# A change to a kernel

A Trainium2 kernel in raw Bass. Each change is traced through the code before it is run; then its result is given, and at the end why.

## The inputs

From the reference program:

~~~python
D_MODEL = 1024
BATCH = 1
SEQ = 512
DEPTH = 2
CHUNK = 64
Q_BLOCK = 128
N_MIXERS = 2
SB_HEADS = 16
SB_HEAD_DIM = D_MODEL // SB_HEADS
DIFF_HEADS = 8
DIFF_HEAD_DIM = D_MODEL // (2 * DIFF_HEADS)
DIFF_V_DIM = 2 * DIFF_HEAD_DIM
ROPE_THETA = 500000.0
ROT_DIM = DIFF_HEAD_DIM // 4
D_FF = -(-8 * D_MODEL // (3 * 256)) * 256
EPS = 1e-6
NEG_INF = -1e30
N_SB = (DEPTH + 1) // 2
N_DIFF = DEPTH // 2
DEPTH_2 = 1
NORM_EPS = 1e-6
POOL_WINDOWS = (2, 4, 8, 16)
POOL_GROUPS = 4
POOL_WIDTH = D_MODEL // 2
POOL_GROUP_DIM = POOL_WIDTH // POOL_GROUPS
ATTN_HEADS = 8
ATTN_HEAD_DIM = 64
ATTN_WIDTH = ATTN_HEADS * ATTN_HEAD_DIM
SSD_HEAD_DIM = 64
SSD_WIDTH = D_MODEL
SSD_HEADS = SSD_WIDTH // SSD_HEAD_DIM
SSD_GROUPS = 2
SSD_STATE = 128
SSD_CONV = 4
SSD_CHUNK = 128
SSD_CONV_CH = SSD_WIDTH + 2 * SSD_GROUPS * SSD_STATE
N_BRANCH = 3
FFN_DIM = 2816
FFN_CONV = 3
IN_TOTAL = sum(IN_SPLITS)
_drawn_inputs = setup_inputs
def setup_inputs(seed=0):
    out = dict(first_inputs(seed))
    for name, value in second_inputs(seed + 1).items():
        if name != "x":
            out[name + "_2"] = value
    return out
def setup_inputs(seed=0):
    import zlib
    import numpy as np
    out = dict(_drawn_inputs(seed))
    spreads = {}
    factors = {'q_norm': 4.804,
     'k_norm': 4.826,
     'lambda_k1': 175.104,
     'lambda_q2': 6.997,
     'lambda_k2': 8.0,
     'sub_norm': 4.884,
     'norm_mix_2': 4.574,
     'ssd_conv_b_2': 6.147,
     'ssd_norm_2': 23.5,
     'norm_ffn_2': 6.045,
     'ffn_conv_b_2': 6.19,
     'norm_final_2': 25.535,
     'lambda_q1': 64.0,
     'ssd_d_2': 64.0,
     'pool_scale_2': 2.715}
    for name, (base, spread) in spreads.items():
        noise = np.random.default_rng([zlib.crc32(name.encode()), seed]).standard_normal(out[name].shape)
        drawn = base * np.exp(spread * noise) if base else spread * noise
        out[name] = jnp.asarray(drawn.astype(out[name].dtype))
    for name, factor in factors.items():
        out[name] = (out[name] * factor).astype(out[name].dtype)
    return out
~~~

## The kernel

This version passes the check below. Parts that the changes do not touch are left out, as marked.

~~~python
import numpy as np
import concourse.bass as bass
from concourse import mybir
from contextlib import ExitStack
P = 128
SEQ = 512
DM = 1024
KT = DM // P
DFF = 2816
FT = DFF // P
NB = SEQ // P
HIDE = -float(2 ** 100)
EPS = 1e-6
LAM_INIT = 0.8 - 0.6 * float(np.exp(-0.3 * 1))
PI = 3.1415925
TWO_PI = (6.28125, 0.0019350051879882812, 3.0198673e-07)
# ... lines 17 to 23 stand in the diff
T_HALF_PI = T_EPS + 1
T_EXACT = T_HALF_PI + 1
T_COLS = T_EXACT + len(EXACT) * P
POOL_WINDOWS = (2, 4, 8, 16)
X_Q, X_F, X_Z, X_XS = 512, 2048, 2056, 3080
X_BC = X_XS + DM
X_DT, X_GATE = 4616, 4632
BC_TILES = (0, 2, 1, 3)
def shape_tables():
    k, q = np.arange(P)[:, None], np.arange(P)[None, :]
    t = {
        "ident": k == q,
        "neg_from": -1.0 * (k >= q),
        "neg_ones": -np.ones((P, P)),
        "ones": np.ones((P, P)),
# ... lines 39 to 45 stand in the diff
    }
    out = np.zeros((P, T_COLS), np.float32)
    for n, name in enumerate(TABLES):
        out[:, n * P:(n + 1) * P] = t[name]
    for n, name in enumerate(EXACT):
        out[:, T_EXACT + n * P:T_EXACT + (n + 1) * P] = t[name]
    for g, w in enumerate(POOL_WINDOWS):
        out[:, T_RC + 16 * g:T_RC + 16 * g + 16] = 1.0 / np.minimum(np.arange(16) + 1, w)
    inv = (np.float32(500000.0) ** (-np.arange(0, 16, 2, dtype=np.float32) / np.float32(16))).astype(np.float32)
    lane = np.arange(P) % 64
    out[:, T_FREQ] = np.where(lane < 16, inv[lane % 8], 0.0)
    out[:, T_EPS] = EPS
    out[:, T_HALF_PI] = np.pi / 2
    return out
R_ANORM, R_FNORM, R_MNORM, R_FNORM2, R_FINAL = 0, 16, 32, 40, 48
R_PSCALE, R_SCW, R_SCB, R_SNORM = 56, 60, 108, 120
R_FCW, R_FCB, R_QN, R_KN, R_SUB = 128, 260, 304, 305, 306
R_ALL = 307
class At:
    def __init__(self, first, reg=None, step=0):
# ... lines 66 to 84 left out
        self.eng, self.sem, self.start, self.n = eng, sem, start, 0
# ... lines 86 to 100 left out
def three_blocks(nc, tables, x, positions, attn_norm, w_in, w_out, q_norm, k_norm, lambda_q1, lambda_k1,
# ... lines 102 to 116 left out
    with ctx:
        def sem(name):
            return ctx.enter_context(nc.semaphore(name))
# ... lines 120 to 131 left out
        exact = fixed("exact", [P, len(EXACT) * P], f32r)
# ... lines 133 to 145 left out
            def new(name, shape, dt=f32):
                t = nc.alloc_sbuf_tensor_at(name, shape, dt, offset=at[0])
                at[0] += 4 * int(np.prod(shape[1:])) + 31 & ~31
                assert at[0] <= nc.sbuf_usable_end, (name, at[0], nc.sbuf_usable_end)
                return t
            return new
        new = place(0)
# ... lines 153 to 155 left out
        exact_in = new("exact_in", [P, len(EXACT) * P])
        lam_in, lam_prod, lam_sum = new("lam_in", [P, 4, 64]), new("lam_prod", [P, 2, 64]), new("lam_sum", [P, 2])
        new = place(0)
# ... lines 159 to 172 left out
        new = place(mix0)
# ... lines 174 to 179 left out
        new = place(0)
# ... lines 181 to 183 left out
        new = place(48 * 1024)
        y_raw = new("y_raw", [P, KT, SEQ])
        new = place(64 * 1024)
        pad = [new(f"pad{s}", [P, 16 + SEQ]) for s in range(3)]
        pdev, pout = new("pdev", [P, SEQ]), new("pout", [P, SEQ])
        new = place(64 * 1024)
# ... lines 190 to 196 left out
        new = place(64 * 1024)
# ... lines 198 to 201 left out
        Bt = [new(f"Bt{g}", [P, NB, P]) for g in range(2)]
        CB = [new(f"CB{g}", [P, SEQ]) for g in range(2)]
        z_raw, y_t, y_sq = new("z_raw", [P, SEQ]), new("y_t", [P, SEQ]), new("y_sq", [P, SEQ])
        E = [new(f"E{a}", [P, SEQ]) for a in range(2)]
        L = [new(f"L{a}", [P, SEQ]) for a in range(2)]
        CE = [new(f"CE{a}", [P, SEQ]) for a in range(2)]
        state = new("state", [P, 3, P])
        new = place(32 * 1024)
        xs = [new(f"xs{s}", [P, SEQ]) for s in range(2)]
        zs = [new(f"zs{s}", [P, SEQ]) for s in range(2)]
        xd = [new(f"xd{s}", [P, NB, P]) for s in range(2)]
        xdd = [new(f"xdd{s}", [P, NB, P]) for s in range(2)]
        new = place(91 * 1024)
        fd_z, fd_l = new("fd_z", [48, SEQ]), new("fd_l", [48, SEQ])
        fd_0, fd_c = new("fd_0", [48, SEQ]), new("fd_c", [48, SEQ])
        new = place(99 * 1024)
        fprob += [new(f"fprob{s}", [P, SEQ]) for s in (2, 3)]
        new = place(103 * 1024)
        grs = [new(f"grs{g}", [P, SEQ]) for g in range(2)]
# ... lines 221 to 226 stand in the diff
        g_sig = [new("g_sig0", [P, SEQ])]
        new = place(107 * 1024)
        g_sig.append(new("g_sig1", [P, SEQ]))
        m_sum = new("m_sum", [P, SEQ])
        new = place(64 * 1024)
        fin = new("fin", [P, KT, SEQ])
        out_tok = new("out_tok", [P, NB, DM])
        new = place(96 * 1024)
        cpad = [new(f"cpad{s}", [P, 2 + SEQ]) for s in range(2)]
        cout = [new(f"cout{s}", [P, SEQ]) for s in range(2)]
        new = place(0)
        gu_hi = new("gu_hi", [P, FT, SEQ], f32r)
        gu_lo = new("gu_lo", [P, FT, SEQ], f32r)
        gate = new("gate", [P, SEQ])
        gate_s = new("gate_s", [P, SEQ])
        up = new("up", [P, SEQ])
        gu = new("gu", [P, SEQ])
        lin = [ctx.enter_context(nc.psum_tensor(f"lin{s}", [P, SEQ], f32)) for s in range(2)]
        S = [ctx.enter_context(nc.psum_tensor(f"S{s}", [P, SEQ], f32)) for s in range(4)]
        ob = ctx.enter_context(nc.psum_tensor("ob", [P, SEQ], f32))
        misc = ctx.enter_context(nc.psum_tensor("misc", [P, SEQ], f32))
# ... lines 248 to 250 left out
        def table_r(name):
            n = EXACT.index(name)
            return exact[:, n * P:(n + 1) * P]
# ... lines 254 to 262 left out
        vec_tr, vec_ready = sem("vec_tr"), sem("vec_ready")
        x_tr = sem("x_tr")
        sq_ready, sq_sums = sem("sq_ready"), sem("sq_sums")
        x_sq = sem("x_sq")
        ss_done = sem("ss_done")
        rs_ready = sem("rs_ready")
        resid = sem("resid")
        stored = sem("stored")
        sp_turn = sem("sp_turn")
        sb_z, sb_soft_t, sb_soft, sb_exp_in = sem("sb_z"), sem("sb_soft_t"), sem("sb_soft"), sem("sb_exp_in")
        sb_w, sb_pv, sb_vtr, sb_vt, sb_o = sem("sb_w"), sem("sb_pv"), sem("sb_vtr"), sem("sb_vt"), sem("sb_o")
        df_z, df_max, df_p, df_mix = sem("df_z"), sem("df_max"), sem("df_p"), sem("df_mix")
        df_tr, df_copied, df_pv, df_vtr, df_vt = sem("df_tr"), sem("df_copied"), sem("df_pv"), sem("df_vtr"), sem("df_vt")
        df_sq, df_sum, df_rs, df_rot, df_qk = sem("df_sq"), sem("df_sum"), sem("df_rs"), sem("df_rot"), sem("df_qk")
        df_osq, df_osum, df_ors, df_o = sem("df_osq"), sem("df_osum"), sem("df_ors"), sem("df_o")
        pl_0, pl_step, pl_mix = sem("pl_0"), sem("pl_step"), sem("pl_mix")
        fd_in = sem("fd_in")
        fd_soft, fd_step, fd_dec, fd_tr, fd_kept = sem("fd_soft"), sem("fd_step"), sem("fd_dec"), sem("fd_tr"), sem("fd_kept")
        fx_z, fx_max, fx_p, fx_n, fx_tr = sem("fx_z"), sem("fx_max"), sem("fx_p"), sem("fx_n"), sem("fx_tr")
        fx_copied, fx_pv, fx_o, fx_vtr, fx_vt = sem("fx_copied"), sem("fx_pv"), sem("fx_o"), sem("fx_vtr"), sem("fx_vt")
# ... lines 283 to 289 stand in the diff
        prep, prep_act = sem("prep"), sem("prep_act")
        ff_silu, ff_step = sem("ff_silu"), sem("ff_step")
        block = ctx.enter_context(nc.Block())
        def kview(w):
            return w.rearrange("(k p) n -> p k n", p=P)
        @block.sync
        def _(sp):
            N_SETUP = [0]
            def setup(dst, src, to=setup_in):
                sp.dma_start(dst, src).then_inc(to, 16)
                N_SETUP[0] += 1
            def load(u, w, col, kt0=0, kts=KT):
                sp.wait_ge(lo_ready, u.of(1, 1))
                if kts == 4:
                    sp.sem_inc(sp_turn, 1)
                sp.dma_start(raw[u.slot][:, 0:kts, :], kview(w)[:, kt0:kt0 + kts, bass.ds(col, P)])\
                  .then_inc(raw_in[u.slot], 16)
            sp.dma_start(tab[:, :], tables[:, 0:T_EXACT]).then_inc(tab_in, 16)
            sp.dma_start(rows[0][R_ANORM:R_ANORM + 16, :], attn_norm.rearrange("l (k p) -> (l k) p", p=P)).then_inc(tab_in, 16)
            for c, x_c in enumerate(x_in):
                k = slice(2 * P * c, 2 * P * c + 2 * P)
# ... lines 311 to 332 left out
            for n, v in enumerate((lambda_q1, lambda_k1, lambda_q2, lambda_k2)):
# ... lines 334 to 340 left out
            def qkv(layer, pairs, w, u0, cols):
                def one(n, last=None, loaded=0):
                    for j, c in enumerate(cols[loaded:], loaded):
# ... lines 344 to 368 left out
            if until == 3:
# ... lines 370 to 382 left out
                def merge_tile(f, last=None):
                    for b, (w, kts) in enumerate(((p_pool_2, 4), (p_attn_2, 4), (p_ssd_2, KT))):
# ... lines 385 to 412 left out
        def _(act):
# ... lines 414 to 424 left out
            def token_scale(n, u=None):
# ... lines 426 to 429 left out
                act.activation(rsB[:, :], misc[:, :], ACT.Ln, scale=1.0 / DM, bias=eps_col).then_inc(rs_ready, 1)
                act.wait_ge(rs_ready, 2 * n + 1)
                act.activation(rsB[:, :], rsB[:, :], ACT.Exp, scale=-0.5).then_inc(rs_ready, 1)
            def rotary_and_exps():
# ... lines 434 to 437 left out
                act.activation(cosT[:, :], whole[:, :], ACT.Sin, scale=-1.0, bias=tab[:, T_HALF_PI:T_HALF_PI + 1])\
# ... lines 439 to 441 left out
                act.activation(lam_sum[:, :], lam_sum[:, :], ACT.Exp).then_inc(prep_act, 1)
                act.activation(cols[32:48, C_A:C_A + 1], cols[32:48, C_A:C_A + 1], ACT.Exp).then_inc(prep_act, 1)
            def stick_breaking(u0):
                def head(n, a):
                    H = n.scale(2) + a
                    for idx, j in enumerate((3, 2, 1, 0)):
                        t = soft_t[:, OFF[j]:OFF[j] + SPAN[j]]
                        act.wait_ge(sb_z, H.of(4, idx + 1))
                        act.activation(t, S[j][:, 0:SPAN[j]], ACT.Abs).then_inc(sb_soft_t, 1)
                        act.wait_ge(sb_soft_t, H.of(12, 3 * idx + 1))
                        act.activation(t, t, ACT.Exp, scale=-1.0).then_inc(sb_soft_t, 1)
                        act.wait_ge(sb_soft_t, H.of(12, 3 * idx + 2))
                        act.activation(t, t, ACT.Ln, bias=1.0).then_inc(sb_soft_t, 1)
                def weights(n, a):
                    H = n.scale(2) + a
                    act.wait_ge(sb_pv, H.of(1, 1))
                    for idx, j in enumerate((0, 1, 2, 3)):
                        act.wait_ge(sb_exp_in, H.of(4, idx + 1))
                        act.activation(wgt[:, OFF[j]:OFF[j] + SPAN[j]], S[j][:, 0:SPAN[j]], ACT.Exp).then_inc(sb_w, 1)
# ... lines 461 to 476 left out
            def differential(u0, v0):
                def exps(n, i):
                    N = P * (i + 1)
                    act.wait_ge(df_max, n.of(12, 3 * i + 3))
                    for m in range(2):
                        act.activation(prob[i % 2][m][:, 0:N], S[2 * (i % 2) + m][:, 0:N], ACT.Exp,
                                       bias=dmax[:, i % 2, m:m + 1], accum_out=dsum[:, i % 2, m:m + 1]).then_inc(df_p, 1)
# ... lines 484 to 486 left out
                def qk_scale(n, j):
                    act.wait_ge(df_sum, n.of(2, j + 1))
                    act.activation(q_rs[:, :], (ob, S[0])[j][:, :], ACT.Ln, scale=1.0 / 64, bias=eps_col).then_inc(df_rs, 1)
                    act.wait_ge(df_rs, n.of(4, 2 * j + 1))
                    act.activation(q_rs[:, :], q_rs[:, :], ACT.Exp, scale=-0.5).then_inc(df_rs, 1)
                def out_norm(n):
# ... lines 493 to 495 left out
                    act.activation(o_rs[:, :], ob[:, :], ACT.Ln, scale=1.0 / P, bias=eps_col).then_inc(df_ors, 1)
                    act.wait_ge(df_ors, n.of(2, 2))
                    act.activation(o_rs[:, :], o_rs[:, :], ACT.Exp, scale=-0.5).then_inc(df_ors, 1)
# ... lines 499 to 540 left out
            def forget_and_dt():
# ... lines 542 to 544 left out
                act.activation(fd_l[:, :], fd_z[:, :], ACT.Abs).then_inc(fd_soft, 1)
                act.wait_ge(fd_soft, 1)
                act.activation(fd_l[:, :], fd_l[:, :], ACT.Exp, scale=-1.0).then_inc(fd_soft, 1)
                act.wait_ge(fd_soft, 2)
                act.activation(fd_l[:, :], fd_l[:, :], ACT.Ln, bias=1.0).then_inc(fd_soft, 1)
                hi(At(U_FOX + 2))
                act.wait_ge(fd_step, FD_SUMS)
                for c in range(NB):
                    act.activation(fd_l[32:48, P * c:P * c + P], fd_c[32:48, P * c:P * c + P], ACT.Exp, scale=-1.0,
                                   bias=fd_c[32:48, P * c + P - 1:P * c + P]).then_inc(fd_dec, 1)
            def forgetting():
                def exps(H, i):
                    N = P * (i + 1)
                    act.wait_ge(fx_max, 8 * H + 2 * i + 2)
                    act.activation(fprob[i][:, 0:N], S[i][:, 0:N], ACT.Exp, bias=fmax[:, i:i + 1],
# ... lines 560 to 577 left out
                    act.activation((Bf, CT[0], Bf, CT[1])[t][:, :], conv[:, :], ACT.Silu).then_inc(cv_silu, 1)
            def ssd():
                def silu_x(n):
                    act.wait_ge(cv_step, 16 + 4 * n + 4)
                    act.activation(xs[n % 2][:, :], conv[:, :], ACT.Silu).then_inc(cv_silu, 1)
                def silu_z(n):
                    act.wait_ge(evac, V_SSD + 2 * n + 2 + CREDIT)
                    act.activation(zs[n % 2][:, :], z_raw[:, :], ACT.Silu).then_inc(sd_z, 1)
                def group_scale(g):
                    act.wait_ge(sd_gs, 4 * g + 4)
                    act.activation(grs[g][:, :], S[3][:, :], ACT.Ln, scale=1.0 / 512, bias=eps_col).then_inc(sd_grs, 1)
                    act.wait_ge(sd_grs, 2 * g + 1)
                    act.activation(grs[g][:, :], grs[g][:, :], ACT.Exp, scale=-0.5).then_inc(sd_grs, 1)
                hi(At(U_SSD + 1))
                silu_x(0)
                hi(At(U_SSD + 2))
                silu_z(0)
                for n in range(KT):
                    hi(At(U_SSD + 2 * n + 3))
# ... lines 597 to 607 stand in the diff
                    if n < KT - 1:
                        silu_z(n + 1)
                    act.wait_ge(sd_out, 2 * n + 2)
                    act.wait_ge(sd_gs, n)
                    act.activation(y_sq[:, :], y_raw[:, n, :], ACT.Square).then_inc(sd_sq, 1)
                group_scale(1)
            def merge():
                def one(f, last, first=False):
                    for b in range(3):
                        if not (first and b == 0):
                            hi(f.scale(6) + (U_MRG + 2 * b + 1))
                            hi(f.scale(6) + (U_MRG + 2 * b + 2))
                        act.wait_ge(evac, f.of(6, V_MRG + 2 * b + 1 + CREDIT))
                        act.activation(g_sig[b % 2][:, :], g_raw[b % 2][:, :], ACT.Sigmoid).then_inc(mg_sig, 1)
                one(At(0), False, True)
                one(At(1), False)
                by_two(act, KT, one, 2)
            def conv_swiglu(u0):
                def one(f, last, first=False):
# ... lines 627 to 662 left out
            if until == 3:
# ... lines 664 to 678 left out
                for f in range(KT):
                    act.wait_ge(fin_tr, f + 1)
                    act.activation(out_tok[:, :, P * f:P * f + P], S[f % 4][:, :].rearrange("p (b c) -> p b c", b=NB),
                                   ACT.Copy).then_inc(fin_out, 1)
        @block.vector
        def _(dve):
# ... lines 685 to 713 left out
            def stick_breaking(u0, v0):
# ... lines 715 to 720 left out
                def values(n):
                    dve.wait_ge(sb_vtr, n.of(1, 1))
                    dve.tensor_copy(vt[n.slot][:, :, :], misc[:, :].rearrange("p (b c) -> p b c", b=NB))\
                       .then_inc(sb_vt, 1)
                def softplus(n, a):
                    H = n.scale(2) + a
                    s = Steps(dve, sb_soft, H.scale(12))
                    for idx, j in enumerate((3, 2, 1, 0)):
                        blk = slice(OFF[j], OFF[j] + SPAN[j])
                        dve.wait_ge(sb_soft_t, H.of(12, 3 * idx + 3))
                        s.did(dve.scalar_tensor_tensor(soft[:, blk], S[j][:, 0:SPAN[j]], 0.0, soft_t[:, blk], ALU.max, ALU.add))
# ... lines 732 to 759 left out
            def differential(u0, v0):
                def maxima(n, i):
                    s = Steps(dve, df_max, n.scale(12) + 3 * i)
                    dve.wait_ge(df_z, n.of(4, i + 1))
                    for m in range(2):
                        s.did(dve.tensor_reduce(dmax[:, i % 2, m:m + 1], S[2 * (i % 2) + m][:, 0:P * (i + 1)], AX.X, ALU.max))
# ... lines 766 to 779 left out
                def keep_turned(n, i):
# ... lines 781 to 783 left out
                    dve.tensor_copy(diffT[:, 0:i + 1, P * i:P * i + P],
                                    misc[:, 0:P * (i + 1)].rearrange("p (j c) -> p j c", c=P)).then_inc(df_copied, 1)
# ... lines 786 to 799 left out
                def qk_turn(n, j):
# ... lines 801 to 805 left out
                    s.did(dve.tensor_tensor(q_n[:, :], (ob, S[0])[j][:, :], sinT[:, :], ALU.mult))
                    s.settle()
                    s.did(dve.tensor_tensor((qb, kb)[j][n.slot][:, :], q_c[:, :], q_n[:, :], ALU.add))
                def values(n):
                    dve.wait_ge(df_vtr, n.of(1, 1))
                    dve.tensor_copy(vt[n.slot][:, :, :], misc[:, :].rearrange("p (b c) -> p b c", b=NB)).then_inc(df_vt, 1)
# ... lines 812 to 875 left out
            def pooling():
# ... lines 877 to 888 left out
                for g, w in enumerate(POOL_WINDOWS):
# ... lines 890 to 894 left out
                    src, k = 0, 1
                    while k < w:
                        dst = 1 if src != 1 else 2
                        steps.did(dve.tensor_tensor(pad[dst][:, 16:], pad[src][:, 16:], pad[src][:, 16 - k:16 + SEQ - k], ALU.add))
                        steps.settle()
                        src, k = dst, 2 * k
                    if g:
                        mixed(g - 1)
                    steps.did(dve.scalar_tensor_tensor(pdev[:, 16:], pad[src][:, 32:], 1.0 / w, pad[0][:, 32:], ALU.mult, ALU.subtract))
                    steps.did(dve.tensor_tensor(pdev[:, 0:16], pad[src][:, 16:32], tab[:, T_RC + 16 * g:T_RC + 16 * g + 16], ALU.mult))
# ... lines 905 to 914 left out
            def forget_and_dt():
                s = Steps(dve, fd_step, At(0))
                s.did(dve.memset(fd_0[:, :], 0.0))
                for c_ in (c_plus, c_minus):
# ... lines 919 to 921 left out
                dve.tensor_tensor(fd_z[:, :], lin[v.slot][0:48, :], rsB[0:48, :], ALU.mult).then_inc(evac, 1)
                dve.wait_ge(evac, v.of(1, LIN0))
                for r in (slice(0, 8), slice(32, 48)):
                    s.did(dve.tensor_scalar(fd_z[r, :], fd_z[r, :], cols[r, C_FDB:C_FDB + 1], None, ALU.add))
# ... lines 926 to 928 left out
                s.did(dve.scalar_tensor_tensor(fd_l[0:8, :], fd_z[0:8, :], 0.0, fd_l[0:8, :], ALU.min, ALU.subtract))
                s.did(dve.scalar_tensor_tensor(fd_z[32:48, :], fd_z[32:48, :], 0.0, fd_l[32:48, :], ALU.max, ALU.add))
                s.settle()
                s.did(dve.tensor_tensor_scan(fd_c[0:8, :], fd_l[0:8, :], fd_0[0:8, :], 0.0, ALU.add, ALU.add))
                s.did(dve.tensor_scalar(fd_l[32:48, :], fd_z[32:48, :], cols[32:48, C_A:C_A + 1], None, ALU.mult))
                s.settle()
                for c in range(NB):
                    k = slice(P * c, P * c + P)
                    s.did(dve.tensor_tensor_scan(fd_c[32:48, k], fd_l[32:48, k], fd_0[32:48, k], 0.0, ALU.add, ALU.add))
                s.settle()
                for r, r_lo in ((slice(0, 8), slice(64, 72)), (slice(32, 48), slice(96, 112))):
                    s.did(dve.tensor_scalar(c_plus[r, :], fd_c[r, :], 1.0, None, ALU.mult))
                    s.settle()
                    s.did(dve.tensor_scalar(c_minus[r, :], c_plus[r, :].bitcast(f32), -1.0, None, ALU.mult))
                    s.did(dve.tensor_tensor(c_plus[r_lo, :], fd_c[r, :], c_plus[r, :].bitcast(f32), ALU.subtract))
                    s.did(dve.tensor_tensor(c_minus[r_lo, :], c_plus[r, :].bitcast(f32), fd_c[r, :], ALU.subtract))
# ... lines 945 to 947 left out
                s.did(dve.tensor_tensor(fd_l[32:48, :], fd_z[32:48, :], fd_l[32:48, :], ALU.mult))
                assert s.n == FD_ALL
            def forgetting():
                def values(n):
                    dve.wait_ge(fx_vtr, n + 1)
                    dve.tensor_copy(fvt[n % 2][:, :, :], misc[:, :].rearrange("p (b c) -> p b c", b=NB)).then_inc(fx_vt, 1)
                def maximum(H, i):
                    dve.wait_ge(fx_z, 4 * H + i + 1)
                    dve.tensor_reduce(fmax[:, i:i + 1], S[i][:, 0:P * (i + 1)], AX.X, ALU.max).then_inc(fx_max, 1)
# ... lines 957 to 964 left out
                def keep(H, i):
# ... lines 966 to 968 left out
                    dve.tensor_copy(fprobT[:, 0:i + 1, P * i:P * i + P],
                                    S[i][:, 0:P * (i + 1)].rearrange("p (j c) -> p j c", c=P)).then_inc(fx_copied, 1)
# ... lines 971 to 999 left out
                    dve.wait_ge(cv_silu, done)
                s.settle()
                dve.tensor_tensor(convB[:, 3:], lin[v.slot][:, :], rsB[:, :], ALU.mult).then_inc(evac, 1)
                dve.wait_ge(evac, v.of(1, LIN0))
                w = [vec[:, R_SCW + 12 * k + t:R_SCW + 12 * k + t + 1] for k in range(4)]
                s.did(dve.tensor_scalar(conv[:, :], convB[:, 3:], w[3], vec[:, R_SCB + t:R_SCB + t + 1], ALU.mult, ALU.add))
                for k in range(3):
                    s.settle()
                    s.did(dve.scalar_tensor_tensor(conv[:, :], convB[:, k:k + SEQ], w[k], conv[:, :], ALU.mult, ALU.add))
            def bc_tiles():
                dve.memset(convB[:, 0:3], 0.0).then_inc(cv_0, 1)
                dve.wait_ge(cv_0, 1)
                for t in range(3):
                    causal_conv(8 + BC_TILES[t], At(V_BC + t), At(U_BC + t), t)
                    if t == 1:
                        fox_output(3)
                for g in range(2):
                    if g:
                        causal_conv(8 + BC_TILES[3], At(V_BC + 3), At(U_BC + 3), 3)
# ... lines 1019 to 1025 stand in the diff
                def z_tile(n):
                    v = At(V_SSD + 2 * n + 1)
                    leave(v, At(U_SSD + 2 * n + 1))
                    dve.wait_ge(sd_z, n)
                    dve.tensor_tensor(z_raw[:, :], lin[v.slot][:, :], rsB[:, :], ALU.mult).then_inc(evac, 1)
                def x_tokens(n):
                    dve.wait_ge(sd_tr, n + 1)
                    x4 = misc[:, :].rearrange("p (c a d) -> p c a d", c=NB, a=2)
                    for k, dst in enumerate((xd, xdd)):
                        dve.tensor_tensor(dst[n % 2][:, :, :].rearrange("p c (a d) -> p c a d", a=2), x4,
                                          dtT[:, k, :, 2 * n:2 * n + 2].unsqueeze(3).to_broadcast([P, NB, 2, 64]),
                                          ALU.mult).then_inc(sd_xd, 1)
                def states(n):
                    s = Steps(dve, sd_h, At(5 * n))
                    dve.wait_ge(sd_st, n + 1)
                    s.did(dve.tensor_copy(state[:, 0, :], S[2][:, 0:P]))
                    for c in (1, 2):
                        s.settle()
                        for a in range(2):
                            k = slice(64 * a, 64 * a + 64)
                            s.did(dve.scalar_tensor_tensor(state[:, c, k], state[:, c - 1, k], E[a][:, P * c + P - 1:P * c + P],
                                                           S[2][:, P * c + 64 * a:P * c + 64 * a + 64], ALU.mult, ALU.add))
                x_tile(0)
                z_tile(0)
                x_tokens(0)
                for n in range(KT):
                    g = n // 4
                    for a in range(2):
                        dve.wait_ge(sd_E, 2 * n + a + 1)
                        dve.tensor_tensor(CE[a][:, P:], CT[g][:, P:], E[a][:, P:], ALU.mult).then_inc(sd_CE, 1)
                    states(n)
# ... lines 1057 to 1064 stand in the diff
                    if n in (5, 6):
                        for m in (2 * n - 10, 2 * n - 9):
                            dve.wait_ge(sd_grs, 2)
                            dve.scalar_tensor_tensor(y_raw[:, m, :], y_raw[:, m, :], vec[:, R_SNORM + m:R_SNORM + m + 1],
                                                     grs[0][:, :], ALU.mult, ALU.mult).then_inc(sd_post, 1)
                    s = Steps(dve, sd_out, At(2 * n))
                    dve.wait_ge(sd_y, n + 1)
                    if n:
                        s.settle()
                    s.did(dve.scalar_tensor_tensor(y_t[:, :], xs[n % 2][:, :], cols[:, C_D + n:C_D + n + 1], ob[:, :], ALU.mult, ALU.add))
                    s.settle()
                    dve.wait_ge(sd_z, n + 1)
                    s.did(dve.tensor_tensor(y_raw[:, n, :], y_t[:, :], zs[n % 2][:, :], ALU.mult))
            def normed(n):
                s = Steps(dve, sd_post, At(4 + 2 * n if n < 4 else 3 * n))
                s.settle()
                if n == 0:
                    dve.wait_ge(sd_out, 2 * KT)
                    dve.wait_ge(sd_y, KT)
                y_n = y_raw[:, n, :]
# ... lines 1085 to 1174 left out
            def finish_preparing():
# ... lines 1176 to 1181 left out
                for a in range(2):
                    k = slice(64 * a, 64 * a + 64)
# ... lines 1184 to 1198 left out
            for f in range(KT):
                dve.wait_ge(x_tr, f + 1)
                dve.tensor_copy(xT[:, f, :], S[f % 4][:, :]).then_inc(x_kept, 1)
                if f == 0:
                    dve.wait_ge(vec_tr, 1)
                    dve.tensor_copy(vec[:, 0:16], ob[:, 0:16]).then_inc(vec_ready, 1)
                else:
                    h_lo_tile(f - 1)
            h_lo_tile(KT - 1)
            for l in range(min(until, 2)):
                if l:
                    dve.wait_ge(rs_ready, 4 * l + 2)
                (stick_breaking, differential)[l](U_QKV[l], V_QKV[l])
                residual(V_WO[l], U_WO[l], R_WO[l], G_AFTER_WO[l])
                dve.wait_ge(rs_ready, 4 * l + 4)
                swiglu(l, U_FF[l], V_FF[l])
                residual(V_DN[l], U_DN[l] + 2, R_DN[l], G_AFTER_DN[l], 3)
            if until == 3:
                dve.wait_ge(rs_ready, 10)
                last_mix = pooling()
                last_mix(3)
# ... lines 1220 to 1225 stand in the diff
                merge()
                residual(V_WO[2], U_WO[2], R_WO[2], G_AFTER_WO[2])
                dve.wait_ge(rs_ready, 12)
                conv_swiglu(U_FF[2], V_FF[2])
                residual(V_DN[2], U_DN[2] + 2, R_DN[2], G_AFTER_DN[2], 3)
                final()
        @block.tensor
        def _(pe):
            pe.sem_inc(lin_done, CREDIT)
            for one_ahead in (sb_pv, df_pv):
                pe.sem_inc(one_ahead, 1)
            def product(u, v, hi, lo, k0=0, kts=KT, first=True, last=True, parts=(0, 1, 2), ks=None, late=None):
                acc, wh, wl = lin[v.slot][:, :], w_hi[u.slot], w_lo[u.slot]
                ks = range(kts) if ks is None else ks
                for part in parts:
                    if part == 0:
                        pe.wait_ge(hi_ready, u.of(1, 1))
                        if first:
                            pe.wait_ge(evac, v.of(1, 1))
# ... lines 1245 to 1253 left out
            def sum_squares(r0):
                pe.wait_ge(sq_sums, r0 + KT + 1)
                pe.matmul(misc[:, :], table("ones"), sq_sum[:, :], start=True, stop=False)
                pe.wait_ge(sq_ready, r0 + KT + CREDIT)
                pe.matmul(misc[:, :], table("ones"), sq[:, :], start=False, stop=True).then_inc(ss_done, 1)
            def begin_out(l, f, parts, rows=range(KT - 1)):
                product(At(U_WO[l] + f), At(V_WO[l] + f), o_hi, o_lo, parts=parts, ks=rows)
            def stick_breaking(u0, v0, late):
                def scores(n, a):
                    H, rows_ = n.scale(2) + a, slice(64 * a, 64 * a + 64)
                    pe.wait_ge(sb_w, H.of(4, 1))
                    for j in (3, 2, 1, 0):
                        pe.matmul(S[j][:, 0:SPAN[j]], kb[n.slot][rows_, P * j:P * j + P], qb[n.slot][rows_, P * j:SEQ],
                                  start=True, stop=True)
                    for j in (3, 2, 1, 0):
                        pe.matmul(S[j][:, 0:P], table_r("ident"), table_r("hide_sb"), start=False, stop=True,
                                  skip_group_check=True).then_inc(sb_z, 1)
                def exponents(n, a):
                    pe.wait_ge(sb_soft, (n.scale(2) + a).of(12, 12))
                    for j in range(NB):
                        for part in (soft_hi, soft_lo):
                            ins = pe.matmul(S[j][:, 0:SPAN[j]], table_r("neg_from"), part[:, OFF[j]:OFF[j] + SPAN[j]],
                                      start=False, stop=True, skip_group_check=True)
                        for j2 in range(j + 1, NB):
                            for part in (soft_hi, soft_lo):
                                ins = pe.matmul(S[j][:, P * (j2 - j):SPAN[j]], table_r("neg_ones"),
                                                part[:, OFF[j2]:OFF[j2] + SPAN[j2]], start=False, stop=True, skip_group_check=True)
                        ins.then_inc(sb_exp_in, 1)
                def weigh(n, a):
                    H, cols = n.scale(2) + a, slice(64 * a, 64 * a + 64)
# ... lines 1284 to 1291 left out
                def turn_values(n):
                    pe.wait_ge(evac, n.of(3, v0 + 3 + CREDIT))
                    pe.wait_ge(sb_vt, n.of(1))
                    for b in range(NB):
                        ins = pe.transpose(misc[:, b * P:(b + 1) * P], vf[:, b * P:(b + 1) * P], table("ident"))
# ... lines 1297 to 1329 left out
            def differential(u0, v0, late):
                def scores(n, i):
# ... lines 1332 to 1334 left out
                    for m in range(2):
                        rows_, dst = slice(64 * m, 64 * m + 64), S[2 * (i % 2) + m]
                        pe.matmul(dst[:, 0:N], qb[n.slot][rows_, P * i:P * i + P], kb[n.slot][rows_, 0:N], start=True, stop=True)
                    for m in range(2):
                        ins = pe.matmul(S[2 * (i % 2) + m][:, P * i:N], table_r("ident"), table_r("hide_diff"), start=False,
                                        stop=True, skip_group_check=True)
                    ins.then_inc(df_z, 1)
                def turn_diff(n, i):
# ... lines 1343 to 1345 left out
                    for j in range(i + 1):
                        ins = pe.transpose(misc[:, P * j:P * j + P], diff[i % 2][:, P * j:P * j + P], table("ident"))
                    ins.then_inc(df_tr, 1)
                def qk_sum(n, j, ahead=True):
# ... lines 1350 to 1352 left out
                    pe.matmul((ob, S[0])[j][:, :], table("ones64"), q_sq[:, :], start=True, stop=True).then_inc(df_sum, 1)
                def qk_swap(n, j):
                    pe.wait_ge(df_qk, n.of(8, 4 * j + 1))
                    pe.matmul((ob, S[0])[j][:, :], table("rope_swap"), q_n[:, :], start=True, stop=True).then_inc(df_rot, 1)
# ... lines 1357 to 1364 left out
                def turn_values(n, v_at):
                    pe.wait_ge(evac, v_at)
                    for b in range(NB):
                        ins = pe.transpose(misc[:, b * P:(b + 1) * P], vf[:, b * P:(b + 1) * P], table("ident"))
# ... lines 1369 to 1425 left out
            def residual(u0, v0, hi, lo, parts, late, begun=False):
                def one(f, last=None, late=None, ks=None):
                    for n, (k0, kts) in enumerate(parts):
# ... lines 1429 to 1454 left out
            def forgetting():
                def linear(n, j, parts=(0, 1, 2)):
                    product(At(U_FOX + 3 * n + j), At(V_FOX + 3 * n + j), h_hi, h_lo, parts=parts)
                def turn_values(n):
                    pe.wait_ge(evac, V_FOX + 3 * n + 3 + CREDIT)
                    for b in range(NB):
                        ins = pe.transpose(misc[:, b * P:(b + 1) * P], fv[:, b * P:(b + 1) * P], table("ident"))
                    ins.then_inc(fx_vtr, 1)
                def scores(n, a, i):
                    N, h = P * (i + 1), 2 * n + a
                    pick = table_r("pick")[:, h:h + 1]
                    pe.matmul(S[i][:, 0:N], c_plus[:, P * i:N], pick.to_broadcast([P, N]), start=False, stop=True,
                              skip_group_check=True)
                    pe.matmul(S[i][:, 0:N], pick.to_broadcast([P, P]), c_minus[:, 0:N], start=False, stop=True,
                              skip_group_check=True)
                    pe.matmul(S[i][:, P * i:N], table_r("ident"), table_r("hide_causal"), start=False, stop=True,
                              skip_group_check=True).then_inc(fx_z, 1)
                def products(n, a):
                    r, h = slice(64 * a, 64 * a + 64), 2 * n + a
                    for i in range(NB):
                        N = P * (i + 1)
                        pe.wait_ge(fx_copied, 4 * (h - 1) + i + 1) if h else None
                        pe.matmul(S[i][:, 0:N], fq[n % 2][r, P * i:N], fk[n % 2][r, 0:N], start=True, stop=True)
                def turn(H, i):
                    pe.wait_ge(fx_n, 8 * H + 2 * i + 2)
                    for j in range(i + 1):
                        ins = pe.transpose(S[i][:, P * j:P * j + P], fprob[i][:, P * j:P * j + P], table("ident"))
                    ins.then_inc(fx_tr, 1)
                def weigh(n, a):
                    H, k = 2 * n + a, slice(64 * a, 64 * a + 64)
                    pe.wait_ge(fx_copied, 4 * H + 4)
                    if a == 0:
                        pe.wait_ge(fx_o, 2 * n)
                    pe.wait_ge(fx_vt, n + 1)
                    for j in range(NB):
                        ins = pe.matmul(ob[k, P * j:SEQ], fvt[n % 2][:, j, k], fprobT[:, j, P * j:SEQ], start=j == 0, stop=j == NB - 1)
                    ins.then_inc(fx_pv, 1)
# ... lines 1492 to 1503 stand in the diff
                        products(n, a)
                        for i in range(NB):
                            scores(n, a, i)
                        if a == 0:
                            turn_values(n)
                        if n == 3:
                            product(At(U_BC + a), At(V_BC + a), h_hi, h_lo)
                        elif a == 0:
                            linear(n + 1, 0)
                        else:
                            linear(n + 1, 1, (1, 2))
                            linear(n + 1, 2, (0,))
                        for i in range(NB):
                            turn(2 * n + a, i)
                        if n < 3:
                            linear(n + 1, 1 + a, (0,) if a == 0 else (1, 2))
                        weigh(n, a)
            def bc_tiles():
                def group(g):
                    pe.wait_ge(cv_silu, 2 * g + 2)
                    pe.wait_ge(bc_kept, 2 * g)
                    for b in range(NB):
                        ins = pe.transpose(misc[:, b * P:(b + 1) * P], Bf[:, b * P:(b + 1) * P], table("ident"))
                    ins.then_inc(bc_tr, 1)
                    for c in range(NB):
                        k = slice(P * c, P * c + P)
                        ins = pe.matmul(S[0][:, k], Bf[:, k], CT[g][:, k], start=True, stop=True)
# ... lines 1531 to 1537 left out
            def group_sum(n):
                if n == 4:
                    pe.wait_ge(sd_grs, 2)
                pe.wait_ge(sd_sq, n + 1)
                pe.matmul(S[3][:, :], table("ones"), y_sq[:, :], start=n % 4 == 0, stop=n % 4 == 3).then_inc(sd_gs, 1)
            def ssd():
                def turn_x(n):
                    pe.wait_ge(cv_silu, 4 + n + 1)
                    for b in range(NB):
                        ins = pe.transpose(misc[:, b * P:(b + 1) * P], xs[n % 2][:, b * P:(b + 1) * P], table("ident"))
                    ins.then_inc(sd_tr, 1)
                pe.wait_ge(bc_kept, 4)
                turn_x(0)
                for n in range(KT):
                    g = n // 4
                    pe.wait_ge(sd_xd, 2 * n + 2)
                    for c in range(3):
                        ins = pe.matmul(S[2][:, P * c:P * c + P], Bt[g][:, c, :], xdd[n % 2][:, c, :], start=True, stop=True)
                    ins.then_inc(sd_st, 1)
                    for a in range(2):
                        e = 2 * n + a
                        pick = table_r("pick")[:, 32 + e:33 + e]
                        pe.matmul(S[a][:, :], pick.to_broadcast([P, P]), c_plus[:, :], start=True, stop=True).then_inc(sd_dec, 1)
# ... lines 1561 to 1577 stand in the diff
                        product(At(U_MRG + 1), At(V_MRG + 1), yp_hi, yp_lo, 0, 4)
                    if n < KT - 1:
                        turn_x(n + 1)
                    pe.wait_ge(sd_h, 5 * n + 5)
                    pe.wait_ge(sd_CE, 2 * n + 2)
                    pe.wait_ge(sd_G, 2 * n + 2)
                    for c in range(NB):
                        t = slice(P * c, P * c + P)
                        for a in range(2):
                            k = slice(64 * a, 64 * a + 64)
                            ins = pe.matmul(ob[k, t], xd[n % 2][:, c, k], L[a][:, t], start=True, stop=c == 0)
                        if c:
                            for a in range(2):
                                k = slice(64 * a, 64 * a + 64)
                                ins = pe.matmul(ob[k, t], state[:, c - 1, k], CE[a][:, t], start=False, stop=True)
                    ins.then_inc(sd_y, 1)
            def merge():
                def one(f, last, first=False):
                    for b, (hi, lo, kts) in enumerate(((yp_hi, yp_lo, 4), (ya_hi, ya_lo, 4), (ys_hi, ys_lo, KT))):
                        u, v = f.scale(6) + (U_MRG + 2 * b), f.scale(6) + (V_MRG + 2 * b)
# ... lines 1598 to 1609 left out
            def final():
                for f in range(KT):
# ... lines 1612 to 1614 left out
                    for b in range(NB):
                        ins = pe.transpose(S[f % 4][:, b * P:(b + 1) * P], fin[:, f, b * P:(b + 1) * P], table("ident"))
                    ins.then_inc(fin_tr, 1)
            def x_squares(f):
                pe.wait_ge(sq_ready, f + 1 + CREDIT)
                pe.matmul(misc[:, :], table("ones"), (sq, sq_sum)[f % 2][:, :], start=f == 0, stop=f == KT - 1).then_inc(x_sq, 1)
            pe.wait_ge(tab_in, 32)
            pe.transpose(ob[:, 0:16], rows[0][0:16, :], table("ident")[0:16, 0:16]).then_inc(vec_tr, 1)
            for f in range(KT):
# ... lines 1624 to 1627 left out
                for b in range(NB):
                    ins = pe.transpose(S[f % 4][:, b * P:(b + 1) * P], x_tok[:, b, f * P:(f + 1) * P], table("ident"))
# ... lines 1630 to 1636 left out
            for n, m in enumerate((P, P, 51)):
                pe.transpose(ob[:, n * P:n * P + m], rows[n][0:m, :], table("ident")[0:m, 0:m]).then_inc(vec_tr, 1)
# ... lines 1639 to 1699 left out
~~~

## The check

Each version is built for the chip and then run in the instruction-level simulator with its race detector on. The run must end, and the outputs must be finite and agree with the reference within bounds. A version can fail by a data race, a semaphore race, a deadlock, NaN or inf, wrong values, a read of memory that it has not written, or a refusal by the build. The simulator fills memory that was never written with NaN and refuses most reads of bytes that still belong to an earlier tile. The race detector takes semaphore waits and drains, with what follows from them, as order. Queue order serves between TensorE's matmuls and transposes, except in the row-tile case below; on another engine it does not order a compute instruction's write after an earlier compute instruction's read, whatever the distance. It also counts as data races, when nothing orders them, two engines on one PSUM bank and 32-partition quadrant, reads included; two matmuls from different row tiles of one tiling mode into one bank and quadrant; and two Pool instructions in which different Q7 cores both read or both write the same 16 partitions, the cores being counted from each operand's start partition. A wait on an engine's compute instruction covers its earlier compute instructions. Most reads of SBUF or PSUM bytes last written under another tensor's name are refused, padding included.

## Change 1, to the kernel above

~~~diff
--- before.py
+++ after.py
@@ -17,7 +17,7 @@
 ROUND = 12582912.0
 CREDIT = 2
 TABLES = ["ident", "ones", "ones64", "rope_swap"]
-EXACT = ["ident", "neg_from", "neg_ones", "hide_sb", "hide_diff", "hide_causal", "hide_ssd", "pick"]
+EXACT = ["ident", "neg_from", "neg_ones", "hide_sb", "hide_diff", "hide_causal", "keep_ssd", "pick"]
 T_RC = len(TABLES) * P
 T_FREQ = T_RC + 4 * 16
 T_EPS = T_FREQ + 1
@@ -39,7 +39,7 @@
         "hide_sb": HIDE * (k >= q),
         "hide_diff": HIDE * (q // 64 > k // 64),
         "hide_causal": HIDE * (q > k),
-        "hide_ssd": HIDE * (k > q),
+        "keep_ssd": k <= q,
         "pick": k % 64 == q,
         "ones64": k // 64 == q // 64,
         "rope_swap": -1.0 * ((q % 64 < 8) & (k == q + 8)) + 1.0 * ((q % 64 >= 8) & (q % 64 < 16) & (k == q - 8)),
@@ -221,6 +221,7 @@
         new = place(107 * 1024)
         c_plus, c_minus = new("c_plus", [P, SEQ], f32r), new("c_minus", [P, SEQ], f32r)
         dtT = new("dtT", [P, 2, NB, 16])
+        cT = new("cT", [P, NB, 16])
         new = place(64 * 1024)
         m_hi, m_lo = new("m_hi", [P, KT, SEQ], f32r), new("m_lo", [P, KT, SEQ], f32r)
         g_raw = [new(f"g_raw{s}", [P, SEQ]) for s in range(2)]
@@ -283,7 +284,7 @@
         cv_0, cv_step, cv_silu = sem("cv_0"), sem("cv_step"), sem("cv_silu")
         bc_tr, bc_kept = sem("bc_tr"), sem("bc_kept")
         sd_tr, sd_xd, sd_st, sd_h, sd_dec, sd_E = sem("sd_tr"), sem("sd_xd"), sem("sd_st"), sem("sd_h"), sem("sd_dec"), sem("sd_E")
-        sd_seg, sd_L, sd_G, sd_CE, sd_y, sd_out = sem("sd_seg"), sem("sd_L"), sem("sd_G"), sem("sd_CE"), sem("sd_y"), sem("sd_out")
+        sd_L, sd_G, sd_CE, sd_y, sd_out = sem("sd_L"), sem("sd_G"), sem("sd_CE"), sem("sd_y"), sem("sd_out")
         sd_z, sd_sq, sd_gs, sd_grs, sd_post = sem("sd_z"), sem("sd_sq"), sem("sd_gs"), sem("sd_grs"), sem("sd_post")
         mg_sig, mg_step, fin_step, fin_tr, fin_out = sem("mg_sig"), sem("mg_step"), sem("fin_step"), sem("fin_tr"), sem("fin_out")
         exact_done = sem("exact_done")
@@ -597,11 +598,13 @@
                     for a in range(2):
                         act.wait_ge(sd_dec, 2 * n + a + 1)
                         act.activation(E[a][:, :], S[a][:, :], ACT.Exp).then_inc(sd_E, 1)
+                    for a in range(2):
+                        for c in range(NB):
+                            k = slice(P * c, P * c + P)
+                            act.activation(L[a][:, k], S[a][:, k], ACT.Exp,
+                                           bias=cT[:, c, 2 * n + a:2 * n + a + 1]).then_inc(sd_L, 1)
                     if n == 4:
                         group_scale(0)
-                    for a in range(2):
-                        act.wait_ge(sd_seg, 2 * n + a + 1)
-                        act.activation(L[a][:, :], S[a][:, :], ACT.Exp).then_inc(sd_L, 1)
                     if n < KT - 1:
                         silu_x(n + 1)
                     hi(At(U_SSD + 2 * n + 4))
@@ -1019,7 +1022,10 @@
                     dve.wait_ge(bc_tr, 2 * g + 1)
                     dve.tensor_copy(Bt[g][:, :, :], misc[:, :].rearrange("p (b c) -> p b c", b=NB)).then_inc(bc_kept, 1)
                     dve.wait_ge(bc_tr, 2 * g + 2)
-                    dve.tensor_copy(CB[g][:, :], S[0][:, :]).then_inc(bc_kept, 1)
+                    dve.tensor_tensor(CB[g][:, :].rearrange("p (c l) -> p c l", c=NB),
+                                      S[0][:, :].rearrange("p (c l) -> p c l", c=NB),
+                                      table_r("keep_ssd").bitcast(f32).unsqueeze(1).to_broadcast([P, NB, P]),
+                                      ALU.mult).then_inc(bc_kept, 1)
             def ssd():
                 def x_tile(n):
                     causal_conv(n, At(V_SSD + 2 * n), At(U_SSD + 2 * n), 4 + n)
@@ -1057,8 +1063,8 @@
                     if n < KT - 1:
                         x_tile(n + 1)
                     for a in range(2):
-                        dve.wait_ge(sd_L, 2 * n + a + 1)
-                        dve.tensor_tensor(L[a][:, :], L[a][:, :], CB[g][:, :], ALU.mult).then_inc(sd_G, 1)
+                        dve.wait_ge(sd_L, NB * (2 * n + a + 1))
+                        dve.scalar_tensor_tensor(L[a][:, :], L[a][:, :], 1.0, CB[g][:, :], ALU.min, ALU.mult).then_inc(sd_G, 1)
                     if n < KT - 1:
                         z_tile(n + 1)
                         x_tokens(n + 1)
@@ -1220,6 +1226,8 @@
                 forget_and_dt()
                 dve.wait_ge(fd_tr, 1)
                 dve.tensor_copy(dtT[:, :, :, :], misc[:, 0:P].rearrange("p (k c h) -> p k c h", k=2, c=NB)).then_inc(fd_kept, 1)
+                dve.tensor_scalar(cT[:, :, :], misc[:, P:P + 64].rearrange("p (c h) -> p c h", c=NB), -1.0, None,
+                                  ALU.mult).then_inc(fd_kept, 1)
                 forgetting()
                 bc_tiles()
                 ssd()
@@ -1492,12 +1500,12 @@
                 for j in range(3):
                     linear(0, j)
                 pe.wait_ge(fd_step, FD_ALL)
-                for k, src in enumerate((fd_z, fd_l)):
+                for k, src in enumerate((fd_z, fd_l, fd_c)):
                     for c in range(NB):
                         ins = pe.transpose(misc[:, 64 * k + 16 * c:64 * k + 16 * c + 16], src[32:48, P * c:P * c + P],
                                            table("ident")[32:48, 32:48])
                 ins.then_inc(fd_tr, 1)
-                pe.wait_ge(fd_kept, 1)
+                pe.wait_ge(fd_kept, 2)
                 for n in range(4):
                     pe.wait_ge(evac, V_FOX + 3 * n + 2 + CREDIT)
                     for a in range(2):
@@ -1561,17 +1569,6 @@
                     product(At(U_SSD + 2 * n + 2), At(V_SSD + 2 * n + 2), h_hi, h_lo)
                     if n:
                         group_sum(n - 1)
-                    for a in range(2):
-                        e = 2 * n + a
-                        pick = table_r("pick")[:, 32 + e:33 + e]
-                        pe.wait_ge(sd_E, 2 * n + a + 1)
-                        for c in range(NB):
-                            k = slice(P * c, P * c + P)
-                            pe.matmul(S[a][:, k], c_minus[:, k], pick.to_broadcast([P, P]), start=False, stop=True,
-                                      skip_group_check=True)
-                            ins = pe.matmul(S[a][:, k], table_r("ident"), table_r("hide_ssd"), start=False, stop=True,
-                                            skip_group_check=True)
-                        ins.then_inc(sd_seg, 1)
                     if n < KT - 1:
                         product(At(U_SSD + 2 * n + 3), At(V_SSD + 2 * n + 3), h_hi, h_lo)
                     else:
~~~

### Trace

1. The hunks in order.
 - `EXACT` and the table dictionary: `hide_ssd` (HIDE where k > q) becomes `keep_ssd` (1 where k <= q). The list keeps eight names.
 - SBUF: new `cT` [P, 4, 16] f32, 256 bytes, after `dtT` in the region at 107 KiB.
 - Semaphores: `sd_seg` is dropped.
 - ACT `ssd`: L is made as eight Exp activations of 128 columns per n, with bias from `cT`, before `group_scale(0)`. `sd_L` rises by 8 per n.
 - DVE `bc_tiles`: CB is S[0] times the mask.
 - DVE `ssd`: waits on `sd_L` in multiples of NB, then min with 1 and times CB.
 - DVE setup: second read of `misc`, columns 128 to 191, into `cT`; `fd_kept` reaches 2.
 - PE: `fd_c` is also transposed; the wait becomes `fd_kept >= 2`.
 - PE `ssd`: the block adding `c_minus` and the mask to S[0] and S[1] is removed, with its wait on `sd_E`.

2. Does the table layout move? `T_COLS = T_EXACT + len(EXACT) * P` still has eight entries. The boolean mask is stored as 1.0 or 0.0, exact in f32r. The only printed uses of `hide_ssd` are in removed lines.

3. Space and overlap of `cT`. `c_plus` and `c_minus` take 4096 bytes and `dtT` takes 2·4·16·4 = 512, so `cT` lies at 107 KiB + 4608 to + 4864. `g_sig1` and `m_sum` end at 107 KiB + 4096, below it. `grs` ends at 107 KiB. The SSD buffers from 64 KiB reach `state`, well below 107 KiB. The base of `place` is omitted, so a total against `sbuf_usable_end` cannot be formed; growth is 256 bytes.

4. Who writes what the third transpose reads? The DVE scans write `fd_c[32:48, k]` for all four chunks, and `pe.wait_ge(fd_step, FD_ALL)` comes later than those steps. Output columns are 64·2 + 16c to +16, hence 128 to 191 of `misc`, inside its 512. The operands start at partition 32 on both sides, as for `fd_z`. Each output is distinct, and nothing accumulates, so clearing the bank's written bits is harmless.

5. `cT` content. DVE reads `misc[:, P:P + 64]` as (c h) and multiplies by -1: `cT[s, c, e]` = -C_e(s) in chunk c. This follows `dve.wait_ge(fd_tr, 1)`, posted by the last transpose, which the fd_c chunk c = 3 now is. PE goes on only at `fd_kept` 2, after both DVE reads. So `turn_values(0)` cannot write `misc` under the second read.

6. Is ACT ordered after the write of `cT`? ACT waits `sd_dec` 2n+a+1, posted by PE in `ssd`, after PE passed `fd_kept >= 2`. That chain closes the read. A per-partition [P, 1] bias is legal, and S[a] is readable by ACT.

7. The formula. S[a][s, t] is C_e(t) on every partition, from `pick` column 32+e taking rows 32+e and 96+e of `c_plus`. Adding -C_e(s) gives C(t) - C(s), the old sum of `c_plus` and `c_minus`. The bias index `2 * n + a` equals e: at n=0, 0 and 1; at n=7, 14 and 15, the last of 16. The chunk index matches slice k. The bias is the full fp32 value instead of a hi and lo pair, so precision holds.

8. The mask. CB is `Bf` as stationary and `CT` as moving, so partitions are s and columns are t. Keeping k <= q is the complement of hiding k > q. The broadcast [P, 4, 128] matches S[0] seen as (c l). Only one operand is in PSUM. `exact` was already read by PE matmuls before the `bc_tr` increments on which DVE waits, so its filling precedes this read.

9. Counts of `sd_L`. At n=0, a=0 gives 4 and a=1 gives 8; DVE waits 4·1 and 4·2. At n=4, waits are 36 and 40, and ACT has posted 32 before. At n=7, they are 60 and 64; the end is 64. Every increment comes from ACT in queue order.

10. What did the removed waits protect? Overwrite of S[a] at n+1 by `start=True`: before y(n), PE waits `sd_G >= 2n+2`. DVE posts that after `sd_L >= 8n+8`, so all ACT reads of S[0] and S[1], E's included, are finished. Within n, PE writes S[1] while ACT may read S[0]; those are different banks. For n=0, `pe.wait_ge(bc_kept, 4)` covers DVE's reads of S[0].

11. Overwrite of L and E by ACT at n: PE read L[a] in y(n-1), before the `sd_dec` matmuls of n. PE had waited for `sd_G`, `sd_CE` and `sd_h` of n-1, which cover the DVE accesses. The ACT wait on `sd_dec` covers all of them. CE at n follows `sd_E`, which follows the same `sd_dec`.

12. Does moving `group_scale(0)` close a cycle? At n=4, ACT does E and L, then waits `sd_gs >= 4`. PE posts that in `group_sum(3)`, after the product for U_SSD+10, whose `hi` ACT did in trip n=3 (U_SSD+11 as its count). `group_sum(3)` needs `sd_sq >= 4`, done at n=3. DVE first waits on `sd_grs` at n=5, and PE in `group_sum(4)` also at n=5. No cycle.

13. The unmasked half. For s > t, C(t) - C(s) is positive, because C falls: ACT's decay is exp(C_end - C). Over 128 steps it may pass about 88, and Exp then gives inf in L. Does inf times the zero of CB give NaN? `scalar_tensor_tensor(L, L, 1.0, CB, ALU.min, ALU.mult)` takes the minimum first: inf becomes 1, and 1·0 = 0. Kept entries are at most 1 apart from rounding on the diagonal, so min does not hurt them. Both addends of the exponent are finite, so no NaN arises.

14. What remains is whether an inf in the intermediate L is itself counted. The check asks for finite outputs; its list names inf without a place. The draws of the decay and dt inputs are not printed, so the size of C is open. The printed consumer of raw L is only the min.

15. Weighing. The orders in steps 6, 10 and 11 hold through `fd_kept`, `sd_dec` and `sd_G`; counts and indices agree. The riskiest new access is the unmasked Exp into L, closed for the outputs by `ALU.min` before `ALU.mult`; a stricter test of intermediates would make it an inf on the way. Next is PE's overwrite of S[a], closed by `pe.wait_ge(sd_G, 2 * n + 2)`. The forecast is a pass, with the overflowing intermediate as the main reserve.

Verdict before the run: it passes the check (chance of passing: 71 in 100).

### Result

The version produced NaN or inf.

~~~text
NonfiniteError: dt.float32@S0_set:[[512, 128], [1, 128]]_acted has 6949 nonfinite elements, 42.413330078125%
~~~

## Trying a fix

Steps 13 and 14 found this: unmasked Exp overflows. The message names the activation result of a 128 by 128 block of `S0`; 6949 of its 16384 elements are 42.413330078125%. The exponent must be capped at zero before Exp, as `ALU.min` comes too late.

~~~diff
--- before.py
+++ after.py
@@ -285,5 +285,5 @@
         bc_tr, bc_kept = sem("bc_tr"), sem("bc_kept")
         sd_tr, sd_xd, sd_st, sd_h, sd_dec, sd_E = sem("sd_tr"), sem("sd_xd"), sem("sd_st"), sem("sd_h"), sem("sd_dec"), sem("sd_E")
-        sd_L, sd_G, sd_CE, sd_y, sd_out = sem("sd_L"), sem("sd_G"), sem("sd_CE"), sem("sd_y"), sem("sd_out")
+        sd_gap, sd_L, sd_G, sd_CE, sd_y, sd_out = sem("sd_gap"), sem("sd_L"), sem("sd_G"), sem("sd_CE"), sem("sd_y"), sem("sd_out")
         sd_z, sd_sq, sd_gs, sd_grs, sd_post = sem("sd_z"), sem("sd_sq"), sem("sd_gs"), sem("sd_grs"), sem("sd_post")
         mg_sig, mg_step, fin_step, fin_tr, fin_out = sem("mg_sig"), sem("mg_step"), sem("fin_step"), sem("fin_tr"), sem("fin_out")
@@ -602,6 +602,10 @@
                         for c in range(NB):
                             k = slice(P * c, P * c + P)
-                            act.activation(L[a][:, k], S[a][:, k], ACT.Exp,
-                                           bias=cT[:, c, 2 * n + a:2 * n + a + 1]).then_inc(sd_L, 1)
+                            act.activation(L[a][:, k], S[a][:, k], ACT.Relu, scale=-1.0,
+                                           bias=cT[:, c, 2 * n + a:2 * n + a + 1]).then_inc(sd_gap, 1)
+                        act.wait_ge(sd_gap, NB * (2 * n + a + 1))
+                        for c in range(NB):
+                            k = slice(P * c, P * c + P)
+                            act.activation(L[a][:, k], L[a][:, k], ACT.Exp, scale=-1.0).then_inc(sd_L, 1)
                     if n == 4:
                         group_scale(0)
@@ -1227,5 +1231,5 @@
                 dve.wait_ge(fd_tr, 1)
                 dve.tensor_copy(dtT[:, :, :, :], misc[:, 0:P].rearrange("p (k c h) -> p k c h", k=2, c=NB)).then_inc(fd_kept, 1)
-                dve.tensor_scalar(cT[:, :, :], misc[:, P:P + 64].rearrange("p (c h) -> p c h", c=NB), -1.0, None,
+                dve.tensor_scalar(cT[:, :, :], misc[:, P:P + 64].rearrange("p (c h) -> p c h", c=NB), 1.0, None,
                                   ALU.mult).then_inc(fd_kept, 1)
                 forgetting()
~~~

Relu gives max(C(s) - C(t), 0), so Exp with scale -1.0 gets no positive argument and stays near 1 at most; kept entries are unchanged. `sd_gap` rises by 4 per `a` and orders the in-place Exp, while `sd_L` keeps its counts and still covers the last read of `S[a]`. One semaphore is added where `sd_seg` was dropped. The risks are support for `ACT.Relu` and a fault hidden behind the first. Chance of passing: 85 in 100.

The patched version passed the check.

The run confirms that capping the argument before Exp removes the overflow that the check reported, and that `ACT.Relu` is accepted; the patched version was not run on a chip. Since `ALU.min` and the zeros of `CB` already made the masked products 0, the patch likely leaves the outputs as they were and only quiets the check. No overlap of engines is shown to be lost, but each block of L now takes two activations, and each `a` one more wait. `ALU.min` stays, though it is now all but redundant. A positive rounding gap on the diagonal now becomes exactly zero before Exp, where `ALU.min` used to bring the result down to 1, so "kept entries are unchanged" holds after the min, not for raw L. No run tested the hunks singly.

## Why change 1 failed

The rule that decides the case is that an infinite activation result stops the run; it comes from the message. Before the change, the `c_minus` matmul formed the gap C(t) - C(s), and the `hide_ssd` matmul then lowered the masked exponents far below zero before Exp, which gave 0. By the code's arithmetic min(inf, 1)·0 = 0, so likely only the checker objects; the chip was not run.

The trace in hindsight. Step 13 found the overflow with the right sign and place. Step 14 then asked "whether an inf in the intermediate L is itself counted" and left it open, and step 15 turned it into a reserve behind a pass. The list of failures names "NaN or inf" apart from wrong values and does not limit it to outputs, so it gave no ground for a pass.

The size of C was called open. Nothing printed bounds it, though, and a mean decay of only about 0.7 per token reaches 88 over a chunk. The removed `hide_ssd` matmul was the guard that made large gaps safe; step 10 asked what the removed waits protected, but only about order, not about range.

Step 3's "well below 107 KiB" for `state` was not shown, since part of that region is left out: the printed SSD buffers alone end at 91.5 KiB. The placement of `cT` played no part in the failure. The order and count steps agree with the printed code, and the patched version, which keeps that placement and those counts of `sd_L`, passed.

To carry over. When a mask moves from before an Exp to after it, show that the exponent on the masked elements cannot overflow, or bound it. A clamp in a later instruction does not help where the checker inspects the activation's own result; there, clamp or mask an argument that can overflow before the Exp.
